# A change to a kernel

A Trainium2 kernel in raw Bass. Each change is traced through the code before it is run; then its result is given, and at the end why.

## The inputs

From the reference program:

~~~python
D_MODEL = 1024
BATCH = 1
SEQ = 1024
DEPTH = 1
CHUNK = 64
RET_HEADS = 8
RET_DQK = 64
RET_DV = 128
SB_HEADS = 8
SB_DH = 64
SB_BLOCK = 128
D_FF = 4 * D_MODEL
ROPE_BASE = 10000.0
EPS = 1e-6
RET_QK = RET_HEADS * RET_DQK
RET_V = RET_HEADS * RET_DV
SB_W = SB_HEADS * SB_DH
IN_SPLITS = (RET_QK, RET_QK, RET_V, RET_V, SB_W, SB_W, SB_W, D_MODEL, D_MODEL)
D_IN = 2 * RET_QK + 2 * RET_V + 3 * SB_W + 2 * D_MODEL
kernel_name = "hybrid_retention_stickbreaking_block"
_drawn_inputs = setup_inputs
def setup_inputs(seed: int = 0) -> dict:
    key = jax.random.key(seed)
    ks = jax.random.split(key, 18)
    nrm = jax.random.normal
    f32 = jnp.float32
    x = nrm(ks[0], (BATCH, SEQ, D_MODEL), f32)
    c = nrm(ks[1], (BATCH, D_MODEL), f32)
    offset = jax.random.randint(ks[2], (BATCH, 1), 0, 256, dtype=jnp.int32) * CHUNK
    positions = (offset + jnp.arange(SEQ, dtype=jnp.int32)[None, :]).astype(jnp.int32)
    ada_w = nrm(ks[3], (DEPTH, D_MODEL, 6 * D_MODEL), f32) * D_MODEL ** -0.5
    ada_b = 0.01 * nrm(ks[4], (DEPTH, 6 * D_MODEL), f32)
    pre_mix_g = 1.0 + 0.02 * nrm(ks[5], (DEPTH, D_MODEL), f32)
    post_mix_g = 1.0 + 0.02 * nrm(ks[6], (DEPTH, D_MODEL), f32)
    pre_ffn_g = 1.0 + 0.02 * nrm(ks[7], (DEPTH, D_MODEL), f32)
    post_ffn_g = 1.0 + 0.02 * nrm(ks[8], (DEPTH, D_MODEL), f32)
    w_in = nrm(ks[9], (DEPTH, D_MODEL, D_IN), f32) * D_MODEL ** -0.5
    ret_gn_g = 1.0 + 0.02 * nrm(ks[10], (DEPTH, RET_V), f32)
    w_ret_branch = nrm(ks[11], (DEPTH, RET_V, D_MODEL), f32) * RET_V ** -0.5
    w_sb_branch = nrm(ks[12], (DEPTH, SB_W, D_MODEL), f32) * SB_W ** -0.5
    w_out = nrm(ks[13], (DEPTH, D_MODEL, D_MODEL), f32) * D_MODEL ** -0.5
    w_ff1 = nrm(ks[14], (DEPTH, D_MODEL, D_FF), f32) * D_MODEL ** -0.5
    w_ff2 = nrm(ks[15], (DEPTH, D_FF, D_MODEL), f32) * D_FF ** -0.5
    return {"x": x, "c": c, "positions": positions, "ada_w": ada_w, "ada_b": ada_b,
            "pre_mix_g": pre_mix_g, "post_mix_g": post_mix_g, "pre_ffn_g": pre_ffn_g,
            "post_ffn_g": post_ffn_g, "w_in": w_in, "ret_gn_g": ret_gn_g,
            "w_ret_branch": w_ret_branch, "w_sb_branch": w_sb_branch, "w_out": w_out,
            "w_ff1": w_ff1, "w_ff2": w_ff2}
def setup_inputs(seed=0):
    import zlib
    import numpy as np
    out = dict(_drawn_inputs(seed))
    spreads = {}
    factors = {'ada_b': 3.199,
     'pre_mix_g': 3.441,
     'post_mix_g': 4.805,
     'pre_ffn_g': 53.121,
     'post_ffn_g': 81.11,
     'ret_gn_g': 60.729}
    for name, (base, spread) in spreads.items():
        noise = np.random.default_rng([zlib.crc32(name.encode()), seed]).standard_normal(out[name].shape)
        drawn = base * np.exp(spread * noise) if base else spread * noise
        out[name] = __import__('jax').numpy.asarray(drawn.astype(out[name].dtype))
    for name, factor in factors.items():
        out[name] = (out[name] * factor).astype(out[name].dtype)
    return out
~~~

## The kernel

This version passes the check below. Parts that the changes do not touch are left out, as marked.

~~~python
import math
from contextlib import ExitStack
import numpy as np
import concourse.bass as bass
from concourse import mybir
P = 128
D = 1024
S = 1024
T = S // P
KC = D // P
HALF = 512
CHUNK = 64
RET_HEADS, RET_DK, RET_DV = 8, 64, 128
SB_DH = 64
EPS = 1e-6
IN_SPLITS = (512, 512, 1024, 1024, 512, 512, 512, D, D)
PIECE = 2048
RAW = PIECE // 2
STICK_G, STICK_TILES = 2, 16
GATE_G, GATE_TILES = 2, 16
RET_G, RET_TILES = 4, 20
MERGE_G, MERGE_TILES = 4, 8
OUT_G, OUT_TILES = 8, 4
FF_G, FF_TILES = 8, 36
FF_UNITS, FF_PRODS, FF_EVS = 11, 7, 32
PC_STICK = 0
PC_GATE = PC_STICK + 3 * STICK_G
PC_RET = PC_GATE + 3 * GATE_G
PC_MERGE = PC_RET + 3 * RET_G
PC_OUT = PC_MERGE + 2 * MERGE_G
PC_FF = PC_OUT + OUT_G
PIECES = PC_FF + 4 * FF_G
TL_STICK = 1
TL_GATE = TL_STICK + STICK_G * STICK_TILES
TL_RET = TL_GATE + GATE_G * GATE_TILES
TL_MERGE = TL_RET + RET_G * RET_TILES
TL_OUT = TL_MERGE + MERGE_G * MERGE_TILES
TL_FF = TL_OUT + OUT_G * OUT_TILES
EA_STICK = 0
EA_GATE = EA_STICK + 16 * STICK_G
EA_RET = EA_GATE + 8 * GATE_G
EA_MERGE = EA_RET + 8 * RET_G
EA_OUT = EA_MERGE + 4 * MERGE_G
EA_FF = EA_OUT + OUT_TILES * OUT_G
EV_GATE = 0
EV_RET = EV_GATE + 8 * GATE_G
EV_MERGE = EV_RET + 12 * RET_G
ADA_V = 8
RAW_STICK = 0
RAW_STICK_IT = 6
RAW_GATE = RAW_STICK + STICK_G * RAW_STICK_IT
RAW_RET = RAW_GATE + 6 * GATE_G
RAW_MERGE = RAW_RET + 6 * RET_G
RAW_OUT = RAW_MERGE + 4 * MERGE_G
RAW_FF = RAW_OUT + 2 * OUT_G
C_C, C_PREMIX, C_PREFFN, C_ADAB, C_GN = 0, 8, 16, 24, 72
C_KDEC, C_ROW2, C_ROW, C_CHUNK, C_FREQ, C_END = 80, 88, 96, 104, 108, 140
MIX = [(c, slice(0, S)) for c in range(6)] + [(c, slice(th * HALF, (th + 1) * HALF)) for th in range(2) for c in (6, 7)]
UNITS = tuple(u for i in range(T) for u in ([(i, 0, i + 1, True)] if i < 4 else [(i, i - 3, i + 1, True), (i, 0, i - 3, False)]))
N_UNITS = len(UNITS)
ALL_UNITS = 4 * N_UNITS
FIRST_UNIT = tuple(k for k, u in enumerate(UNITS) if u[3])
LAST_UNIT = tuple(k for k, u in enumerate(UNITS) if u[1] == 0)
STICK_TILE = ([("q", 0, 0), ("k", 0, 0)] +
# ... lines 65 to 68 left out
TILE_AT = {t: n for n, t in enumerate(STICK_TILE)}
SLOT_FREE = {TILE_AT["k", 0, 1]: 2, TILE_AT["v", 0, 7]: 3, TILE_AT["k", 1, 1]: 4, TILE_AT["k", 2, 1]: 5, TILE_AT["v", 1, 7]: 6, TILE_AT["k", 3, 1]: 7}
LOW_AFTER = tuple(sum(t[0] in "qk" for t in STICK_TILE[:n]) for n in range(len(STICK_TILE) + 1))
STICK_BESIDE = {
# ... lines 73 to 80 left out
CHUNKS_AFTER = {1: (8, 9, 10), 2: (11, 12, 13), 3: (14, 15)}
ADA_PE = (2, 10)
ADA_RING = 3
ADA_ORDER = (1, 0, 2, 4, 3, 5)
TT = ((0, 0), (1, 0), (0, 1), (1, 1))
P1, P4, P6, P5, P7, P3, P2 = range(7)
P_FSLOT = (0, 1, 2, 0, 1, 2, 0)
P_WSLOT = (0, 1, 2, 3, 0, 1, 2)
H_ORDER = ((0, 0), (0, 1), (1, 0), (1, 1), (2, 0), (2, 1), (3, 1), (3, 0))
H_TOKENS = tuple((c, th) for th in range(2) for c in range(4))
C_FREE = (28 - FF_TILES, 32 - FF_TILES, 0, 24 - FF_TILES)
W_FREE = (2, 4, 6, 8, 12, 16, 20)
W_FREE_TOKENS = (5, 6, 7, 8, 12, 16, 20)
F_FREE = (0, 28 - FF_TILES, 32 - FF_TILES, 12, 16, 20, 24)
E_P1, E_P4, E_P6, E_P5, E_P7, E_P3, E_P2 = 0, 4, 8, 12, 16, 24, 28
class Steps:
    def __init__(self, eng, sem):
        self.eng, self.sem, self.n, self.add = eng, sem, 0, None
    def __call__(self, instruction):
        self.n += 1
        instruction.then_inc(self.sem, 1)
        self.eng.wait_ge(self.sem, self.n if self.add is None else self.add + self.n)
    def enter(self, it, per):
        self.add, self.first, self.per = it * per, self.n, per
    def leave(self, turns):
        assert self.n - self.first == self.per, (self.n - self.first, self.per)
        self.n, self.add = self.first + turns * self.per, None
def build_block(nc, x, wstream, ada, ada_rows, smalls, pos, ident, maskd, dprime, adab, postg, out, m1_dram, mods, x2_dram):
    f32, f32r, bf16, i32 = mybir.dt.float32, mybir.dt.float32r, mybir.dt.bfloat16, mybir.dt.int32
    ALU, ACT = mybir.AluOpType, mybir.ActivationFunctionType
    ds = bass.ds
    ctx = ExitStack()
    with ctx:
        def sem(name):
            return ctx.enter_context(nc.semaphore(name))
        def sb(name, shape, dt, c=ctx):
            return c.enter_context(nc.sbuf_tensor(name, shape, dt))
# ... lines 118 to 158 left out
        with ExitStack() as c:
# ... lines 160 to 167 left out
            uu = sb("uu", [P, 2, 2, HALF + 8], f32, c)
            id_b = sb("id_b", [P, P], bf16, c)
            msk_b = sb("msk_b", [P, P], bf16, c)
            ada_r = sb("ada_r", [P, ADA_RING, RAW], f32, c)
        with ExitStack() as c:
# ... lines 173 to 206 left out
        def halves(ap):
            return ap.rearrange("p (a n) -> p a n", a=2)
        gT = qkT[:, :, :].rearrange("p (h a) n -> p h (a n)", h=2)
        ps = ctx.enter_context(nc.psum_tensor("ps", [P, 8, HALF], f32))
# ... lines 211 to 215 left out
        def chunk_bank(u):
            return ps[:, 2 + u % 6 if u < 8 else 4 + (u - 8) % 3, :]
        def x_slot(i):
            return xs[:, (i + 4) % T, :]
        def ada_bank(v, hv):
            return px[0:1, (0, 2, 0, 0)[v] + hv, :]
        def qk_bank(t):
            return ps[:, (6, 7, 0, 1, 2, 3, 6, 7)[t], 0:256]
        def tile_bank(n):
            return ps[:, n, :] if n < 2 else ps[:, 3, :] if n % 2 == 0 else ps[:, 7, :]
        def z_bank(x, w):
            return ps[:, x % 3, 0:w]
        smalls_in, masks_in, n1_recip, x_rows_in, c_ready = sem("smalls_in"), sem("masks_in"), sem("n1_recip"), [sem(f"x_rows_in{n}") for n in range(6)], sem("c_ready")
# ... lines 229 to 231 left out
        gemm_done = sem("gemm_done")
        ev_act, ev_dve = sem("ev_act"), sem("ev_dve")
# ... lines 234 to 239 left out
        ada_in = [sem(f"ada_in{n}") for n in range(ADA_V + 1)]
        qk_low, ada_half = sem("qk_low"), sem("ada_half")
        z_done, sg_done, scan_done, a_done = sem("z_done"), sem("sg_done"), sem("scan_done"), sem("a_done")
        at_tr, at_ready, av_done = sem("at_tr"), sem("at_ready"), sem("av_done")
        sbt_ready, sbt_split, pad_set = sem("sbt_ready"), sem("sbt_split"), sem("pad_set")
# ... lines 245 to 262 left out
        def _(sp):
            def load(src, slot, after):
                if after is not None:
                    sp.wait_ge(*after)
                sp.dma_start(raw[:, slot, :], src).then_inc(raw_full[slot], 16)
            xv = x.rearrange("(t p) d -> p t d", p=P)
            def x_load(n, lo, hi):
                sp.dma_start(xs[:, (lo + 4) % T:(hi + 3) % T + 1, :], xv[:, lo:hi, :]).then_inc(x_rows_in[n], 16)
            def ada_load(n, lo, hi):
                sp.dma_start(ada_s[:, lo:hi, :], ada[lo:hi, :, :].rearrange("k p n -> p k n")).then_inc(ada_in[n], 16)
# ... lines 273 to 282 left out
            def piece_in(n):
                for h in range(2):
                    load(wstream[2 * n + h, :, :], h, (w_split, 4 * n + 2 * h - 2))
            def ada_rows_in(lo, hi):
                for m in range(lo, hi):
                    if m >= ADA_RING:
                        sp.wait_ge(ada_acc, m - ADA_RING + 1)
                    sp.dma_start(ada_r[:, m % ADA_RING, :], ada_rows[m, :, :]).then_inc(ada_row_in[m % ADA_RING], 16)
# ... lines 291 to 308 left out
            def unit(g, j):
                return wstream[ds(2 * PC_FF + 8 * g + j, 1), :, :].rearrange("a p n -> (a p) n")
            def ff_second(g, b, after):
                sp.wait_ge(*after)
                sp.dma_start(w2[:, b, :], unit(g, 4 + b)).then_inc(w2_in[b], 16)
# ... lines 314 to 335 left out
        def _(pool):
            def piece(n, use, slot, free):
                if free is not None:
                    pool.wait_ge(gemm_done, free)
                for h in range(2):
                    part = slice(h * RAW, (h + 1) * RAW)
                    pool.wait_ge(raw_full[h], 16 * use)
                    nc.gpsimd.tensor_tensor(w_hi[:, slot, part], raw[:, h, :], zero[:, 0:1].broadcast_to([P, RAW]), ALU.add).then_inc(w_split, 1)
                    pool.wait_ge(w_split, 4 * n + 2 * h + 1)
                    nc.gpsimd.tensor_tensor(w_lo[:, slot, part], raw[:, h, :], w_hi[:, slot, part].bitcast(f32),
                                            ALU.subtract).then_inc(w_split, 1)
# ... lines 347 to 372 left out
            def add(out_, in0, in1, op):
                return nc.gpsimd.tensor_tensor(out_, in0, in1, op)
            def low(g, u, slot, src):
                pool.wait_ge(ff_whi, FF_UNITS * g + u + 1)
                add(w_lo4[:, slot, :], src, w_hi4[:, slot, :].bitcast(f32), ALU.subtract).then_inc(ff_wlo, 1)
            def ff_group(g):
# ... lines 379 to 387 left out
                add(t2, b22, b11, ALU.subtract).then_inc(ff_t, 1)
                if not first:
                    pool.wait_ge(ff_lo, FF_PRODS * g)
                pool.wait_ge(w2_in[2], 16 * g + 16)
# ... lines 392 to 415 left out
            low(FF_G - 1, 7, 3, b22)
        @block.tensor
        def _(pe):
            def tile(outp, lhs, rhs, chunks, sem=gemm_done, ready=None):
                for k in range(chunks):
                    if ready:
                        pe.wait_ge(*ready(k))
                    (lh, ll), (rh, rl) = lhs(k), rhs(k)
                    nc.tensor.matmul(outp, lh, rh, start=(k == 0), stop=False)
                    nc.tensor.matmul(outp, lh, rl, start=False, stop=False)
                    last = nc.tensor.matmul(outp, ll, rh, start=False, stop=(k == chunks - 1))
                last.then_inc(sem, 1)
            def piece_T(n, slot, xh, xl, free, banks=pg, chunks=KC, cols=256, order=TT, after=None):
                pe.wait_ge(w_split, 4 * n + 4)
                for j, (m, th) in enumerate(order):
                    if free(j) is not None:
                        pe.wait_ge(*free(j))
                    tile(banks[:, j % 4, :],
                         lambda k: tuple(w[:, slot, k * cols + m * P:k * cols + (m + 1) * P] for w in (w_hi, w_lo)),
                         lambda k: (xh[:, k, th * HALF:(th + 1) * HALF], xl[:, k, th * HALF:(th + 1) * HALF]),
                         chunks)
                    if after:
                        after(j)
            def piece_N(n, slot, xh, xl, free, chunks=KC, cols=256, after=None, tiles=range(T), bank=lambda t: pg[:, t % 4, 0:256], ready=None):
                pe.wait_ge(w_split, 4 * n + 4)
                for t in tiles:
                    if free(t) is not None:
                        pe.wait_ge(*free(t))
                    tile(bank(t),
                         lambda k: (xh[:, k, t * P:(t + 1) * P], xl[:, k, t * P:(t + 1) * P]),
                         lambda k: tuple(w[:, slot, k * cols:(k + 1) * cols] for w in (w_hi, w_lo)),
                         chunks, ready=ready if t == tiles[0] else None)
                    if after:
                        after(t)
            pe.sem_inc(gemm_done, 1)
            pe.wait_ge(masks_in, 32)
            pe.wait_ge(dve_own, 1)
            def x_transposed(u):
                th, c = divmod(u, KC)
                if u in (0, 8):
                    pe.wait_ge(n1_x, 4 * (th + 1))
                if u in (6, 7):
                    pe.wait_ge(n1_split, 2 * (u - 5))
                if u >= 11:
                    pe.wait_ge(n1_split, 2 * (u - 2))
                for q in range(4):
                    last = nc.tensor.transpose(chunk_bank(u)[:, q * P:(q + 1) * P],
                                               x_slot(4 * th + q)[:, c * P:(c + 1) * P], id_f[:, :])
                last.then_inc(n1_tr, 1)
            def ada_columns(v, rows_, vector, start, stop):
                for c in range(KC):
                    last = nc.tensor.matmul(ps[:, 0, v * KC + c:v * KC + c + 1], rows_[:, c * P:(c + 1) * P], vector,
                                            start=(start and c == 0), stop=stop, skip_group_check=True)
                return last
            def ada_slice(n):
                v, k = divmod(n, ADA_V)
                if n == 2:
                    pe.wait_ge(c_ready, 2)
                pe.wait_ge(ada_in[n // 2 if n < 15 else 8], 16)
                return ada_columns(v, ada_s[:, n, :], silu_c[:, k:k + 1], n == 2, False)
            def ada_summed(v):
                pe.wait_ge(ada_sum, 7 if v == 0 else 14)
                return ada_columns(v, sg[:, v, :, :].rearrange("p h n -> p (h n)"), ones[:, 0:1], False, True)
            ada_slice(2)
            for u in range(6):
                x_transposed(u)
            ada_summed(0)
            ada_slice(10)
            ada_summed(1).then_inc(ada_mm, 1)
            def passes(outp, hi, lo, r_hi_, r_lo_, start, stop):
                nc.tensor.matmul(outp, hi, r_hi_, start=start, stop=False)
                nc.tensor.matmul(outp, hi, r_lo_, start=False, stop=False)
                return nc.tensor.matmul(outp, lo, r_hi_, start=False, stop=stop)
            def scores(U):
                G, k = divmod(U, N_UNITS)
                i, b0, b1, diagonal = UNITS[k]
                w = (b1 - b0) * P
                if k in (0, 4):
                    pe.wait_ge(qk_low, LOW_AFTER[TILE_AT["k", G, k // 4] + 1])
                if U:
                    pe.wait_ge(sg_done, 4 * U - 2)
                hi, lo = qk_hi[G % 2], qk_lo[G % 2]
                for n, (a, b) in enumerate(((hi, hi), (lo, hi), (hi, lo))):
                    for h in range(2):
                        rows_ = slice(64 * h, 64 * h + 64)
                        last = nc.tensor.matmul(z_bank(2 * U + h, w), a[rows_, 0, i * P:(i + 1) * P], b[rows_, 1, b0 * P:b1 * P],
                                                start=(n == 0), stop=(n == 2 and not diagonal))
                        if n == 2 and not diagonal:
                            last.then_inc(z_done, 1)
                if diagonal:
                    for h in range(2):
                        nc.tensor.matmul(z_bank(2 * U + h, w)[:, w - P:w], id_b[:, :], msk_b[:, :], start=False, stop=True).then_inc(z_done, 1)
            def weights_transposed(U):
                _, b0, b1, _ = UNITS[U % N_UNITS]
                pe.wait_ge(a_done, U + 1)
                if U:
                    pe.wait_ge(at_ready, U)
                for n in range(2 * (b1 - b0)):
                    h, b = divmod(n, b1 - b0)
                    for r in range(2):
                        part = slice(64 * r, 64 * r + 64)
                        last = nc.tensor.transpose(px[:, r, 64 * n:64 * n + 64], sg[part, U % 2, h, b * P:(b + 1) * P], id_f[part, part])
                        if n == 2 * (b1 - b0) - 1:
                            last.then_inc(at_tr, 1)
            def times_v(U):
                G, k = divmod(U, N_UNITS)
                i, b0, b1, _ = UNITS[k]
                g, sub = divmod(G, 2)
                I = T * G + i
                pe.wait_ge(at_ready, U + 1)
                if sub == 0 and k in FIRST_UNIT:
                    pe.wait_ge(ev_act, EA_STICK + TILE_AT["v", g, i] + 1)
                if k in FIRST_UNIT and I:
                    pe.wait_ge(sbt_ready, I)
                for b in range(b0, b1):
                    for h in range(2):
                        half = slice(h * SB_DH, (h + 1) * SB_DH)
                        last = nc.tensor.matmul(px[half, 2, 0:P].rearrange("p (r q) -> p r q", r=2), vs[:, g, b, sub, half],
                                                aT[:, :, 64 * (h * (b1 - b0) + b - b0):64 * (h * (b1 - b0) + b - b0) + 64],
                                                start=(k in FIRST_UNIT and b == b0), stop=(k in LAST_UNIT and b == b1 - 1))
                if k in LAST_UNIT:
                    last.then_inc(av_done, 1)
            def stick_tile(n, k0=0, k1=KC):
                kind, at, tok = STICK_TILE[n]
                piece = 3 * (at // 2) + 2 * (at % 2) if kind in "qk" else 3 * at + 1 if kind == "v" else PC_GATE
                slot = piece % 2
                if k0 == 0:
                    pe.wait_ge(w_split, 4 * piece + 4)
                    if n >= 4:
                        pe.wait_ge(*((ev_act, EA_STICK + n - 1) if STICK_TILE[n - 2][0] in "va" else (qk_low, LOW_AFTER[n - 1])))
                for k in range(k0, k1):
                    if kind == "v":
                        l, r_ = ((a[:, k, tok * P:(tok + 1) * P] for a in (a_hi, a_lo)), (w[:, slot, k * 256:(k + 1) * 256] for w in (w_hi, w_lo)))
                    else:
                        m, th = ("qk".index(kind), tok) if kind in "qk" else TT[tok]
                        l, r_ = ((w[:, slot, k * 256 + m * P:k * 256 + (m + 1) * P] for w in (w_hi, w_lo)),
                                 (a[:, k, th * HALF:(th + 1) * HALF] for a in (a_hi, a_lo)))
                    last = passes(tile_bank(n)[:, 0:256 if kind == "v" else HALF], *l, *r_, k == 0, k == KC - 1)
                if k1 == KC:
                    last.then_inc(gemm_done, 1)
            def gate_tile(j):
                m, th = TT[j]
                pe.wait_ge(w_split, 4 * (PC_GATE + 1) + 4)
                if j < 3:
                    pe.wait_ge(sg_done, 4 * ALL_UNITS - 4 + 2 * j)
                else:
                    pe.wait_ge(ev_act, EA_GATE + 3)
                tile(pg[:, j, :], lambda k: tuple(w[:, 1, k * 256 + m * P:k * 256 + (m + 1) * P] for w in (w_hi, w_lo)),
                     lambda k: tuple(a[:, k, th * HALF:(th + 1) * HALF] for a in (a_hi, a_lo)), KC)
            for k in range(KC):
                pe.wait_ge(n1_split, 2 * (k + 1))
                stick_tile(0, k, k + 1)
                stick_tile(1, k, k + 1)
                if k < 2:
                    x_transposed(6 + k)
            for u in CHUNKS_AFTER[1]:
                x_transposed(u)
            for U in range(ALL_UNITS + 2):
                if U == 2:
                    pe.wait_ge(n1_split, 32)
                if U >= 2:
                    weights_transposed(U - 2)
                if U < ALL_UNITS:
                    scores(U)
                for n, k0, k1 in STICK_BESIDE.get(U, ()):
                    stick_tile(n, k0, k1)
                    for u in CHUNKS_AFTER.get(n, ()):
                        x_transposed(u)
                if U >= ALL_UNITS:
                    gate_tile(U - ALL_UNITS)
                if U >= 2:
                    times_v(U - 2)
            def ada_row(v):
                pe.wait_ge(ada_acc, 8 * v + 8)
                if v == 3:
                    pe.wait_ge(ada_ev, 2 + 2 * v)
                for hv in range(2):
                    last = nc.tensor.matmul(ada_bank(v, hv), ones[:, 0:1], acc[:, v, hv, :], start=True, stop=True)
                last.then_inc(ada_mm, 1)
            for g in range(GATE_G):
                ea, ev = EA_GATE + 8 * g, EV_GATE + 8 * g
                n = PC_GATE + 3 * g
                if g:
                    piece_T(n, g % 2, a_hi, a_lo, lambda j: (ev_dve, ev - 3 + j))
                    ada_row(1)
                    piece_T(n + 1, 1 - g % 2, a_hi, a_lo, lambda j: (ev_act, ea + j + 1))
                    ada_row(2)
                else:
                    gate_tile(2)
                    gate_tile(3)
                    pe.wait_ge(sbt_split, 8)
                piece_T(n + 2, g % 2, sbt_hi, sbt_lo, lambda j: (ev_act, ea + j + 5) if j < 4 else (ev_dve, ev + j - 3),
                        chunks=4, cols=HALF, order=tuple((m, th) for m in range(4) for th in range(2)))
                ada_row(3 * g)
            def ret_group(g, sub, it):
                ea, ev = EA_RET + 8 * g, EV_RET + 12 * g
                n = PC_RET + 3 * g
                def qk_transposed(i):
                    pe.wait_ge(rot_done, 8 * g + i + 1)
                    if i >= 2:
                        pe.wait_ge(qkT_ready, 8 * g + i - 1)
                    for m in range(2):
                        last = nc.tensor.transpose(px[:, i % 2, m * P:(m + 1) * P], qk[:, i, m * P:(m + 1) * P], id_f[:, :])
                    last.then_inc(qk_tr, 1)
                def before(t):
                    if g and t < 3:
                        for u in ((0, 1), (2,), (3,))[t]:
                            r_transposed(g - 1, u)
                piece_N(n, sub, a_hi, a_lo, lambda t: None if t < 2 else (ev_dve, ev - 5 + t) if t < 6 else (ev_dve, ev + t - 5),
                        after=before, bank=qk_bank)
                piece_N(n + 1, 1 - sub, a_hi, a_lo,
                        lambda t: (ev_dve, ev + 3 + t) if t < 4 else (ev_act, ea + t - 3), after=qk_transposed)
                def scores(i):
                    pe.wait_ge(qkT_ready, 8 * g + (8 if i == 0 else i + 1))
                    for h in range(2):
                        last = nc.tensor.matmul(s_banks[:, h, :], qkT[64 * h:64 * h + 64, i, P:2 * P],
                                                qkT[64 * h:64 * h + 64, i, 0:P], start=True, stop=True)
                    last.then_inc(s_done, 1)
                def g_steps(lo, hi):
                    for step in range(lo, hi):
                        (m, th), k = TT[step // KC], step % KC
                        out_ = pg[:, step // KC, :]
                        (wh, wl), (xh, xl) = ((a[:, sub, k * 256 + m * P:k * 256 + (m + 1) * P] for a in (w_hi, w_lo)),
                                              (a[:, k, th * HALF:(th + 1) * HALF] for a in (a_hi, a_lo)))
                        nc.tensor.matmul(out_, wh, xh, start=(k == 0), stop=False)
                        nc.tensor.matmul(out_, wh, xl, start=False, stop=False)
                        last = nc.tensor.matmul(out_, wl, xh, start=False, stop=(k == KC - 1))
                        if k == KC - 1:
                            last.then_inc(gemm_done, 1)
# ... lines 645 to 647 left out
                for i in range(T):
                    if i < T - 1:
                        pe.wait_ge(kdec_done, 8 * g + i + 1)
                        if i:
                            pe.wait_ge(state_done, 7 * g + i)
                        nc.tensor.matmul(kv_bank, qk[:, i, P:2 * P], vr[:, i, :], start=True, stop=True).then_inc(kv_done, 1)
                    g_steps(3 * i, 3 * i + 1)
                    pe.wait_ge(st_ready, 8 * g + i + 1)
# ... lines 656 to 658 left out
                    for h in range(2):
                        e = slice(h * RET_DV, (h + 1) * RET_DV)
                        last = nc.tensor.matmul(o_banks[:, h, :], st_sb[:, i % 2, h, :], vr[:, i, e], start=True, stop=(i == 0))
                    if i:
                        for h in range(2):
                            e = slice(h * RET_DV, (h + 1) * RET_DV)
                            last = nc.tensor.matmul(o_banks[:, h, :], qkT[64 * h:64 * h + 64, i, 0:P],
                                                    state[64 * h:64 * h + 64, (i - 1) % 2, e], start=False, stop=True)
                    last.then_inc(o_done, 1)
                    if i < T - 1:
# ... lines 669 to 672 left out
            def r_transposed(g, u):
                th, h = divmod(u, 2)
                pe.wait_ge(rnorm_done, 16 * g + 8 * (th + 1))
                if u >= 2:
                    pe.wait_ge(r_gated, 4 * g + u - 1)
                for q in range(4):
                    last = nc.tensor.transpose(px[:, u % 2, q * P:(q + 1) * P],
                                               qk[:, 4 * th + q, h * P:(h + 1) * P], id_f[:, :])
                last.then_inc(r_tr, 1)
            for g in range(RET_G):
                ret_group(g, g % 2, g // 2)
            def last_r(j):
                for u in ((0, 1), (2,), (3,), ())[j]:
                    r_transposed(RET_G - 1, u)
# ... lines 687 to 692 left out
            def h2_transposed(u):
                th, c = divmod(u, KC)
                pe.wait_ge(n2_x, 4 * (th + 1))
                if u >= 4:
                    pe.wait_ge(n2_split, 2 * (u - 3))
                for q in range(4):
                    src = xb[:, q, c * P:(c + 1) * P] if th else x_lo[:, 2 * q + c // 4, (c % 4) * P:(c % 4 + 1) * P]
                    last = nc.tensor.transpose(px[:, u % 4, q * P:(q + 1) * P], src, id_f[:, :])
                last.then_inc(n2_tr, 1)
            for p in range(OUT_G):
                if p == 4:
                    pe.wait_ge(mix_lo, 10)
                def after(t):
                    idx = 4 * p + t % 4 - 24
                    if 0 <= idx < 4:
                        h2_transposed(2 * idx)
                        h2_transposed(2 * idx + 1)
# ... lines 710 to 713 left out
            def weight_half(slot, c):
                return tuple(w[:, slot, c * HALF:(c + 1) * HALF] for w in (w_hi4, w_lo4))
            def hidden_half(slot, c, t):
                return tuple(f[:, slot, c, t * P:(t + 1) * P] for f in (f_hi, f_lo))
            def ff_hidden(g, order):
                for j, (c, th) in enumerate(order):
                    pe.wait_ge(ff_wlo, FF_UNITS * g + c + 1)
                    if j >= 4 or isinstance(g, int) and g == 0:
                        pe.wait_ge(ev_act, EA_FF + 8 * g + j - 3)
                    else:
                        pe.wait_ge(ff_ev, FF_EVS * g - FF_EVS + E_P3 + j + 1)
                    tile(pg[:, j % 4, :],
                         lambda k: tuple(w[:, c, k * P:(k + 1) * P] for w in (w_hi4, w_lo4)),
                         lambda k: tuple(r_[:, k, th * HALF:(th + 1) * HALF] for r_ in (r_hi, r_lo)), KC,
                         ready=(lambda k: (n2_split, 4 * j + 2 * k + 2)) if isinstance(g, int) and g == 0 and j % 4 == 0 else None)
                    if isinstance(g, int) and g == 0 and j in (2, 3):
                        for u in range(4 * j, 4 * j + 4):
                            h2_transposed(u)
            def product(g, i, banks, start, free):
                pe.wait_ge(ff_wlo, FF_UNITS * g + 4 + i + 1)
                pe.wait_ge(ff_lo, FF_PRODS * g + i + 1)
                for t in range(4):
                    if free(t) is not None:
                        pe.wait_ge(*free(t))
                    for c in range(2):
                        (fh, fl), (wh, wl) = hidden_half(P_FSLOT[i], c, t), weight_half(P_WSLOT[i], c)
                        nc.tensor.matmul(banks[:, t, :], fh, wh, start=(start and c == 0), stop=False, skip_group_check=not start)
                        nc.tensor.matmul(banks[:, t, :], fh, wl, start=False, stop=False, skip_group_check=not start)
                        last = nc.tensor.matmul(banks[:, t, :], fl, wh, start=False, stop=(c == 1), skip_group_check=not start)
                    last.then_inc(gemm_done, 1)
            def ff_group(g):
                ea, ev = EA_FF + 8 * g, FF_EVS * g
                first = isinstance(g, int)
                ff_hidden(g, H_TOKENS if first else H_ORDER)
                product(g, P1, px, True, lambda t: None if first else (ff_ev, ev - FF_EVS + E_P2 + t + 1))
                product(g, P4, pg, True, lambda t: (ev_act, ea + 4 + t + 1))
                product(g, P6, px, False, lambda t: (ff_ev, ev + E_P1 + t + 1))
                product(g, P5, pg, True, lambda t: (ff_ev, ev + E_P4 + t + 1))
                product(g, P7, px, False, lambda t: (ff_ev, ev + E_P6 + t + 1))
                product(g, P3, pg, False, lambda t: (ff_ev, ev + E_P5 + t + 1))
                product(g, P2, px, True, lambda t: (ff_ev, ev + E_P7 + 2 * t + 2))
            def ff_last(g):
                ev = FF_EVS * g
                ff_hidden(g, H_TOKENS)
                for n in range(16):
# ... lines 759 to 766 left out
                    for k in range(4):
                        b, c = divmod(k, 2)
                        if t in (0, 4) and c == 0:
                            pe.wait_ge(ff_lo, FF_PRODS * g + t // 4 * 2 + b + 1)
                        if n < 2 and c == 0:
                            pe.wait_ge(ff_wlo, FF_UNITS * g + 4 + 2 * d + b + 1)
                        if t < 4:
# ... lines 774 to 778 left out
                        wh, wl = weight_half(2 * d + b, c)
                        nc.tensor.matmul(bank, fh, wh, start=(k == 0), stop=False)
                        nc.tensor.matmul(bank, fh, wl, start=False, stop=False)
                        last = nc.tensor.matmul(bank, fl, wh, start=False, stop=(k == 3))
                    last.then_inc(gemm_done, 1)
            ff_group(0)
# ... lines 785 to 788 left out
        def _(act):
# ... lines 790 to 795 left out
            def piece_high(n, h):
                act.wait_ge(raw_full[h], 16 * (n + 1))
                nc.scalar.activation(w_hi[:, n % 2, h * RAW:(h + 1) * RAW], raw[:, h, :], ACT.Copy).then_inc(stick_whi, 1)
            piece_high(0, 0)
            piece_high(0, 1)
            def square_x(i):
                if i in (0, 2) or i >= 4:
                    act.wait_ge(x_rows_in[i // 2 if i < 4 else i - 2], 16)
                own(nc.scalar.activation(sq[:, :], x_slot(i), ACT.Square, scale=D ** -0.5, accum_out=tiny[:, i:i + 1]))
            def root_x(th):
                nc.scalar.activation(tiny[:, 16 + 4 * th:20 + 4 * th], tiny[:, 4 * th:4 * th + 4], ACT.Sqrt,
                                     bias=tiny[:, 91:92]).then_inc(n1_root, 1)
            def scale_x(u):
                c = u % KC
                act.wait_ge(n1_tr, u + 1)
                nc.scalar.activation(chunk_bank(u), chunk_bank(u), ACT.Identity, bias=shift1[:, c:c + 1],
                                     scale=scale1[:, c:c + 1]).then_inc(n1_sc, 1)
# ... lines 813 to 829 left out
            def high(n):
                kind, at, tok = STICK_TILE[n]
                bank = tile_bank(n)
                act.wait_ge(gemm_done, TL_STICK + n + 1)
                if kind == "v":
                    nc.scalar.activation(vs[:, at, tok, :, :].rearrange("p a d -> p (a d)"), bank[:, 0:256], ACT.Copy).then_inc(ev_act, 1)
                elif kind == "a":
                    m, th = TT[tok]
                    nc.scalar.activation(m1s[:, m, th * HALF:(th + 1) * HALF], bank, ACT.Sigmoid).then_inc(ev_act, 1)
                else:
                    nc.scalar.activation(qk_hi[at % 2][:, "qk".index(kind), tok * HALF:(tok + 1) * HALF], bank, ACT.Copy,
                                         scale=SB_DH ** -0.5 if kind == "q" else 1.0).then_inc(ev_act, 1)
# ... lines 842 to 844 left out
            for u in CHUNKS_AFTER[1]:
                scale_x(u)
            for U in range(ALL_UNITS + 3):
                if U >= 3 and (U - 3) % N_UNITS in LAST_UNIT:
                    G, k = divmod(U - 3, N_UNITS)
                    i = UNITS[k][0]
                    act.wait_ge(av_done, T * G + i + 1)
                    nc.scalar.activation(sbt_f[:, G, i * P:(i + 1) * P], px[:, 2, 0:P], ACT.Copy).then_inc(sbt_ready, 1)
                if 2 <= U < ALL_UNITS + 2:
                    _, b0, b1, _ = UNITS[(U - 2) % N_UNITS]
                    w = (b1 - b0) * P
                    act.wait_ge(at_tr, 2 * (U - 1))
                    nc.scalar.activation(aT[:, :, 0:w], px[:, 0:2, 0:w], ACT.Copy).then_inc(at_ready, 1)
                if U < ALL_UNITS:
                    _, b0, b1, _ = UNITS[U % N_UNITS]
                    w = (b1 - b0) * P
                    for h in range(2):
                        z = z_bank(2 * U + h, w)
                        act.wait_ge(z_done, 2 * U + h + 1)
                        nc.scalar.activation(uu[:, U % 2, h, HALF - w:HALF], z, ACT.Sigmoid, scale=-1.0).then_inc(sg_done, 1)
                        nc.scalar.activation(sg[:, U % 2, h, 0:w], z, ACT.Sigmoid).then_inc(sg_done, 1)
                if late is not None:
                    piece_high(late, 1)
                    late = None
# ... lines 869 to 876 left out
            def row_out(v):
                act.wait_ge(ada_mm, 1 + v + 1)
                for hv in range(2):
                    nc.scalar.activation(acc[0:1, v, hv, :], ada_bank(v, hv), ACT.Copy).then_inc(ada_ev, 1)
                act.wait_ge(ada_ev, 2 + 2 * v + 2)
                act.dma_start(mods[v:v + 1, :], acc[0:1, v, :, :].rearrange("p a n -> p (a n)")).then_inc(mods_out, 16)
            for g in range(GATE_G):
                for j in range(8):
                    if g == 0 and j < 4:
                        continue
                    m, th = TT[j % 4]
                    act.wait_ge(gemm_done, TL_GATE + GATE_TILES * g + j + 1)
                    nc.scalar.activation(m1s[:, 4 * g + 2 * (j // 4) + m, th * HALF:(th + 1) * HALF],
                                         pg[:, j % 4, :], ACT.Sigmoid).then_inc(ev_act, 1)
                    if g and j in (3, 7):
                        row_out(1 + j // 4)
                row_out(3 * g)
# ... lines 894 to 945 left out
            def root_mean_square(src, mean, root, sem, squares=scratch):
                own(nc.scalar.activation(squares, src, ACT.Square, scale=D ** -0.5, accum_out=mean))
                nc.scalar.activation(root, mean, ACT.Sqrt, bias=tiny[:, 91:92]).then_inc(sem, 1)
            def square_y(t):
                act.wait_ge(ev_act, EA_OUT + (16 if t < 4 else 29 + t - 4))
                root_mean_square(y[:, t, :], tiny[:, t:t + 1], tiny[:, 16 + t:17 + t], y_root)
            def square_x2(t):
                act.wait_ge(x2_ready, t + 1)
                act.dma_start(x2_dram[:, t, :], y[:, t, :]).then_inc(x2_out, 16)
                root_mean_square(y[:, t, :], tiny[:, 8 + t:9 + t], tiny[:, 24 + t:25 + t], x2_root)
            def scale_h2(u):
                c = u % KC
                act.wait_ge(n2_tr, u + 1)
                nc.scalar.activation(px[:, u % 4, :], px[:, u % 4, :], ACT.Identity, bias=shift2[:, c:c + 1],
                                     scale=scale2[:, c:c + 1]).then_inc(n2_sc, 1)
            def out_high(j, h):
                act.wait_ge(raw_full[h], 16 * (RAW_OUT // 2 + j + 1))
                act.wait_ge(gemm_done, TL_OUT + OUT_TILES * (j - 1))
                nc.scalar.activation(w_hi[:, j % 2, h * RAW:(h + 1) * RAW], raw[:, h, :], ACT.Copy).then_inc(out_whi, 1)
            def ff_high(c):
                act.wait_ge(raw_full[c % 2], 16 * (RAW_FF // 2 + c // 2 + 1))
                act.wait_ge(gemm_done, TL_FF - 4 if c < 2 else TL_FF)
                nc.scalar.activation(w_hi4[:, c, :], raw[:, c % 2, :], ACT.Copy).then_inc(ff_whi, 1)
            act.wait_ge(cols_ready, 1)
            for e in range(OUT_TILES * OUT_G):
# ... lines 971 to 982 left out
                if 2 <= idx < 6:
                    square_x2(idx - 2)
                if 15 <= e < 25 and e % 4 in (3, 0):
                    out_high((e + 1) // 4 + 1, 0 if e % 4 == 3 else 1)
                if e in (27, 28):
# ... lines 988 to 1005 left out
            def w_high(slot, src, free, *ready):
                act.wait_ge(*ready)
                act.wait_ge(gemm_done, free)
                nc.scalar.activation(w_hi4[:, slot, :], src, ACT.Copy).then_inc(ff_whi, 1)
            def w_first(g, c):
                w_high(c, raw[:, c % 2, :], TL_FF + FF_TILES * g + C_FREE[c], raw_full[c % 2], 16 * (RAW_FF // 2 + c // 2 + 1) + 32 * g)
            def hidden(g, order, j):
                c, th = order[j]
                part = hid[:, c, th * HALF:(th + 1) * HALF]
                act.wait_ge(gemm_done, TL_FF + FF_TILES * g + j + 1)
                nc.scalar.activation(part, pg[:, j % 4, :], ACT.Relu).then_inc(ev_act, 1)
                act.wait_ge(ev_act, EA_FF + 8 * g + j + 1)
                nc.scalar.activation(part, part, ACT.Square).then_inc(ff_sq, 1)
            def ff_group(g):
                tl, first = TL_FF + FF_TILES * g, isinstance(g, int)
                order = H_TOKENS if first else H_ORDER
                def w_second(i, src, *ready):
                    w_high(P_WSLOT[i], src, tl + (W_FREE_TOKENS if first else W_FREE)[i], *ready)
                def f_high(i, src, *ready):
                    act.wait_ge(*ready)
                    act.wait_ge(gemm_done, tl + F_FREE[i])
                    nc.scalar.activation(f_hi[:, P_FSLOT[i], :, :], src, ACT.Copy).then_inc(ff_hi, 1)
                if not first:
                    w_first(g, 2)
                    w_first(g, 3)
# ... lines 1031 to 1066 left out
                def f_high(dst, src, free, sq):
                    act.wait_ge(ff_sq, 8 * g + sq)
                    act.wait_ge(gemm_done, free)
                    nc.scalar.activation(dst, src, ACT.Copy).then_inc(ff_hi, 1)
# ... lines 1071 to 1100 left out
        def _(dve):
            own = Steps(dve, dve_own)
            V = nc.vector
# ... lines 1104 to 1131 left out
            def recip_x(th):
                dve.wait_ge(n1_root, th + 1)
                V.reciprocal(tiny[:, 24 + 4 * th:28 + 4 * th], tiny[:, 16 + 4 * th:20 + 4 * th]).then_inc(n1_recip, 1)
# ... lines 1135 to 1154 left out
            def split_x(u):
                th, c = divmod(u, KC)
                cols = slice(th * HALF, (th + 1) * HALF)
                dve.wait_ge(n1_sc, u + 1)
                V.tensor_copy(a_hi[:, c, cols], chunk_bank(u)).then_inc(n1_split, 1)
                dve.wait_ge(n1_split, 2 * u + 1)
                V.tensor_tensor(a_lo[:, c, cols], chunk_bank(u), a_hi[:, c, cols].bitcast(f32), ALU.subtract).then_inc(n1_split, 1)
# ... lines 1162 to 1167 left out
            def low(n):
                kind, at, tok = STICK_TILE[n]
                m, cols = "qk".index(kind), slice(tok * HALF, (tok + 1) * HALF)
                dve.wait_ge(ev_act, EA_STICK + n + 1)
                V.scalar_tensor_tensor(qk_lo[at % 2][:, m, cols], tile_bank(n), 1.0 if m else SB_DH ** -0.5,
                                       qk_hi[at % 2][:, m, cols].bitcast(f32), ALU.mult, ALU.subtract).then_inc(qk_low, 1)
            low(0)
            low(1)
# ... lines 1176 to 1178 left out
            for U in range(ALL_UNITS):
# ... lines 1180 to 1188 left out
                for h in range(2):
                    run = uu[:, slot, h, HALF - w:HALF if diagonal else HALF + 1][:, ::-1]
                    dve.wait_ge(sg_done, 4 * U + 2 * h + 1)
                    V.tensor_tensor_scan(run, run, run, 1.0, ALU.mult, ALU.bypass).then_inc(scan_done, 1)
                dve.wait_ge(scan_done, 2 * U + 2)
                if k not in LAST_UNIT:
                    V.tensor_copy(uu[:, 1, :, HALF:HALF + 1], uu[:, 0, :, 0:1]).then_inc(pad_set, 1)
                    pads += 1
                dve.wait_ge(sg_done, 4 * U + 4)
                V.tensor_tensor(sg[:, slot, :, 0:w], sg[:, slot, :, 0:w], uu[:, slot, :, HALF - w + 1:HALF + 1], ALU.mult).then_inc(a_done, 1)
                for n, _, k1 in STICK_BESIDE.get(U, ()):
# ... lines 1200 to 1208 left out
            def ada_step(m):
# ... lines 1210 to 1212 left out
                for e in range(2):
# ... lines 1214 to 1223 left out
                    last.then_inc((ada_half, ada_acc)[e], 1)
            dve.wait_ge(at_tr, 2 * ALL_UNITS)
            for g in range(GATE_G):
                for m in range(12, 28) if g else range(4):
# ... lines 1228 to 1239 left out
                def psum4(i):
                    return qk_bank(i).rearrange("p (a h d) -> p a h d", a=4, h=2)
# ... lines 1242 to 1262 left out
                def stats(i):
                    dve.wait_ge(o_copied, 8 * g + i + 1)
                    for h in range(2):
                        last = V.bn_stats(st6[:, h, i, :], qk[:, i, h * P:(h + 1) * P])
                    return last
# ... lines 1268 to 1312 left out
                def low(u):
                    th, h = divmod(u, 2)
                    cols = slice(th * HALF, (th + 1) * HALF)
                    dve.wait_ge(r_hi_done, 4 * g + u + 1)
                    hi, lo = (t[:, ds(2 * g + h, 1), cols].rearrange("p a n -> p (a n)") for t in (r_hi, r_lo))
                    V.tensor_tensor(lo, wide[:, u % 2, :], hi.bitcast(f32), ALU.subtract).then_inc(r_lo_done, 1)
# ... lines 1319 to 1336 left out
            def merge(g, after=None):
                for j in range(4):
                    m, th = TT[j]
                    cols = slice(th * HALF, (th + 1) * HALF)
                    dst = m1[:, 2 * g + m, cols] if isinstance(g, int) else m1[:, ds(2 * g + m, 1), cols].rearrange("p a n -> p (a n)")
                    dve.wait_ge(gemm_done, TL_MERGE + MERGE_TILES * g + 4 + j + 1)
                    dve.wait_ge(ev_act, EA_MERGE + 4 * g + j + 1)
                    V.tensor_tensor(gate[:, j % 2, :], px[:, j, :], gate[:, j % 2, :], ALU.mult).then_inc(ev_dve, 1)
                    dve.wait_ge(ev_dve, EV_MERGE + 4 * g + j + 1)
                    V.tensor_tensor(dst, dst, gate[:, j % 2, :], ALU.add).then_inc(gl_mm, 1)
                    if after:
                        after(j)
            def split_mixed(lo, hi):
                for u in range(lo, hi):
                    c, cols = MIX[u]
                    dve.wait_ge(mix_hi, u + 1)
                    V.tensor_tensor(a_lo[:, c, cols], m1[:, c, cols], a_hi[:, c, cols].bitcast(f32), ALU.subtract).then_inc(mix_lo, 1)
# ... lines 1354 to 1365 left out
            def x_tile(t):
                return x_lo[:, 2 * t:2 * t + 2, :] if t < 4 else x_hi[:, 2 * t - 8:2 * t - 6, :] if t < 7 else halves(xb[:, 3, :])
            def add_y(t):
                dve.wait_ge(y_root, t + 1)
                own(V.reciprocal(tiny[:, 32 + t:33 + t], tiny[:, 16 + t:17 + t]))
                own(V.scalar_tensor_tensor(halves(y[:, t, :]), halves(y[:, t, :]), tiny[:, 32 + t:33 + t], gtg1, ALU.mult, ALU.mult))
                if t in (0, 4, 7):
                    dve.wait_ge(*{0: (x_in[0], 64), 4: (x_in[1], 48), 7: (x_in[2], 16)}[t])
                V.tensor_tensor(halves(y[:, t, :]), halves(y[:, t, :]), x_tile(t), ALU.add).then_inc(x2_ready, 1)
            def norm_x2(t):
                dve.wait_ge(x2_root, t + 1)
                dve.wait_ge(x2_ready, t + 1)
                own(V.reciprocal(tiny[:, 40 + t:41 + t], tiny[:, 24 + t:25 + t]))
                if t == 4:
                    dve.wait_ge(gemm_done, TL_FF)
                V.tensor_scalar(halves(xb[:, t - 4, :]) if t >= 4 else x_tile(t), halves(y[:, t, :]),
                                tiny[:, 40 + t:41 + t], None, ALU.mult).then_inc(n2_x, 1)
            def split_h2(u):
                th, c = divmod(u, KC)
                cols = slice(th * HALF, (th + 1) * HALF)
                dve.wait_ge(n2_sc, u + 1)
                V.tensor_copy(r_hi[:, c, cols], px[:, u % 4, :]).then_inc(n2_split, 1)
                dve.wait_ge(n2_split, 2 * u + 1)
                V.tensor_tensor(r_lo[:, c, cols], px[:, u % 4, :], r_hi[:, c, cols].bitcast(f32), ALU.subtract).then_inc(n2_split, 1)
# ... lines 1390 to 1394 left out
            def second_gate_row():
                dve.wait_ge(rows2_in, 48)
                own(V.tensor_tensor(gtg2[:, :], gtg2[:, :], adab2, ALU.add))
                V.tensor_tensor(gtg2[:, :], gtg2[:, :], postg2, ALU.mult).then_inc(gtg2_ready, 1)
                dve.wait_ge(gtg2_ready, 1)
            def finish(t):
                dve.wait_ge(fin_root, t + 1)
                own(V.reciprocal(tiny[:, 32 + t:33 + t], tiny[:, 16 + t:17 + t]))
                own(V.scalar_tensor_tensor(y[:, t, :], y[:, t, :], tiny[:, 32 + t:33 + t], gtg2[:, :], ALU.mult, ALU.mult))
                if t == 0:
                    dve.wait_ge(fin_x2, 32)
                V.tensor_tensor(y[:, t, :], y[:, t, :], rl_f[:, t, :], ALU.add).then_inc(fin_ready, 1)
# ... lines 1407 to 1409 left out
                def f_low(i, src):
                    dve.wait_ge(ff_hi, FF_PRODS * g + i + 1)
                    V.tensor_tensor(f_lo[:, P_FSLOT[i], :, :], src, f_hi[:, P_FSLOT[i], :, :].bitcast(f32), ALU.subtract).then_inc(ff_lo, 1)
                def evict(i, t, bank, th, d, op, before):
                    dst = y[:, 4 * th + t, d * HALF:(d + 1) * HALF]
                    dve.wait_ge(gemm_done, tl + 8 + 4 * i + t + 1)
                    if first and before == ev:
                        if op == ALU.subtract:
                            V.tensor_scalar(dst, bank, -1.0, None, ALU.mult).then_inc(ff_ev, 1)
                        else:
                            V.tensor_copy(dst, bank).then_inc(ff_ev, 1)
                        return
                    dve.wait_ge(ff_ev, before)
                    V.tensor_tensor(dst, dst, bank, op).then_inc(ff_ev, 1)
# ... lines 1424 to 1479 left out
    def tall(w, *cols):
        block = np.concatenate([w[:, a:a + n] for a, n in cols], axis=1)
        return block.reshape(KC, P, 256).transpose(1, 0, 2).reshape(P, PIECE)
    def flat(w, row, col):
        return w[row:row + HALF, col:col + HALF].reshape(4, P, HALF).transpose(1, 0, 2).reshape(P, PIECE)
    ps = []
# ... lines 1486 to 1518 left out
def kernel(x, c, positions, ada_w, ada_b, pre_mix_g, post_mix_g, pre_ffn_g, post_ffn_g,
# ... lines 1520 to 1522 left out
    A = lambda a: np.asarray(a)
# ... lines 1524 to 1547 left out
    args = [nc.dram_tensor(k, v.shape, mybir.dt.from_np(v.dtype), kind="ExternalInput").ap() for k, v in ins.items()]
    args.append(nc.dram_tensor("out", (S, D), mybir.dt.float32, kind="ExternalOutput").ap())
    for name, shape in (("m1_dram", (P, KC, S)), ("mods", (4, D)), ("x2_dram", (P, T, D))):
        args.append(nc.dram_tensor(name, shape, mybir.dt.float32).ap())
# ... lines 1552 to 1555 left out
~~~

## The check

Each version is built for the chip and then run in the instruction-level simulator with its race detector on. The run must end, and the outputs must be finite and agree with the reference within bounds. A version can fail by a data race, a semaphore race, a deadlock, NaN or inf, wrong values, a read of memory that it has not written, or a refusal by the build. The simulator fills memory that was never written with NaN and refuses most reads of bytes that still belong to an earlier tile. The race detector takes semaphore waits and drains, with what follows from them, as order. Queue order serves between TensorE's matmuls and transposes, except in the row-tile case below; on another engine it does not order a compute instruction's write after an earlier compute instruction's read, whatever the distance. It also counts as data races, when nothing orders them, two engines on one PSUM bank and 32-partition quadrant, reads included; two matmuls from different row tiles of one tiling mode into one bank and quadrant; and two Pool instructions in which different Q7 cores both read or both write the same 16 partitions, the cores being counted from each operand's start partition. A wait on an engine's compute instruction covers its earlier compute instructions. Most reads of SBUF or PSUM bytes last written under another tensor's name are refused, padding included.

## Change 1, to the kernel above

~~~diff
--- before.py
+++ after.py
@@ -492,19 +492,26 @@
                 w = (b1 - b0) * P
                 if k in (0, 4):
                     pe.wait_ge(qk_low, LOW_AFTER[TILE_AT["k", G, k // 4] + 1])
-                if U:
+                if U and not diagonal:
                     pe.wait_ge(sg_done, 4 * U - 2)
                 hi, lo = qk_hi[G % 2], qk_lo[G % 2]
                 for n, (a, b) in enumerate(((hi, hi), (lo, hi), (hi, lo))):
                     for h in range(2):
                         rows_ = slice(64 * h, 64 * h + 64)
                         last = nc.tensor.matmul(z_bank(2 * U + h, w), a[rows_, 0, i * P:(i + 1) * P], b[rows_, 1, b0 * P:b1 * P],
-                                                start=(n == 0), stop=(n == 2 and not diagonal))
-                        if n == 2 and not diagonal:
+                                                start=(n == 0 and not diagonal), stop=(n == 2), skip_group_check=diagonal)
+                        if n == 2:
                             last.then_inc(z_done, 1)
+            def mask_first(U):
+                _, b0, b1, diagonal = UNITS[U % N_UNITS]
+                w = (b1 - b0) * P
                 if diagonal:
+                    if U:
+                        pe.wait_ge(sg_done, 4 * U - 2)
+                    else:
+                        pe.wait_ge(qk_low, LOW_AFTER[TILE_AT["k", 0, 0] + 1])
                     for h in range(2):
-                        nc.tensor.matmul(z_bank(2 * U + h, w)[:, w - P:w], id_b[:, :], msk_b[:, :], start=False, stop=True).then_inc(z_done, 1)
+                        nc.tensor.matmul(z_bank(2 * U + h, w)[:, w - P:w], id_b[:, :], msk_b[:, :], start=True, stop=False, skip_group_check=True)
             def weights_transposed(U):
                 _, b0, b1, _ = UNITS[U % N_UNITS]
                 pe.wait_ge(a_done, U + 1)
@@ -570,6 +577,7 @@
                     x_transposed(6 + k)
             for u in CHUNKS_AFTER[1]:
                 x_transposed(u)
+            mask_first(0)
             for U in range(ALL_UNITS + 2):
                 if U == 2:
                     pe.wait_ge(n1_split, 32)
@@ -583,6 +591,8 @@
                         x_transposed(u)
                 if U >= ALL_UNITS:
                     gate_tile(U - ALL_UNITS)
+                if U + 1 < ALL_UNITS:
+                    mask_first(U + 1)
                 if U >= 2:
                     times_v(U - 2)
             def ada_row(v):
~~~

### Trace

1. The diff, hunk by hunk.
 - In `scores`, the `sg_done` wait is kept only for non-diagonal units. Score matmuls of diagonal units get `start=False` throughout, `stop=(n == 2)` and `skip_group_check=True`. `z_done` now comes from the n == 2 matmul for every unit.
 - The mask matmul moves into `mask_first(U)`, with `start=True, stop=False`, its own `sg_done` wait, or a `qk_low` wait when U is 0. It writes columns `w - P:w` of two z banks (ps banks 0 to 2).
 - `mask_first(0)` is called before the unit loop.
 - `mask_first(U + 1)` is called in trip U, after the stick tiles and before `times_v(U - 2)`.

2. Accumulation bits. Take unit 2, UNITS[2] = (2, 0, 3, True), w = 384. The mask writes columns 256:384 with start. Then the score matmuls write 0:384 without start. Question: do columns 0:256 add onto an older unit's scores? The Trainium skill's PSUM page says that a `first_mm` matmul clears the bits of the whole 2 KiB bank on every quadrant it writes. It adds that a matmul without the flag overwrites where the bit is clear and adds where it is set. The mask's output spans 128 partitions, so all four quadrants are cleared, and then bits are set on 256:384 only. The (hi, hi) matmul overwrites 0:256 and adds on 256:384, and the (lo, hi) and (hi, lo) matmuls add everywhere. The result is scores plus mask, as before. For U = 0, w = 128 and the mask covers all the columns. For w = 512 (unit (4, 1, 5, True)) the mask covers 384:512 and the bank is exactly full.

3. Does anything touch those bits between the mask and its scores? After `mask_first(U + 1)` PE issues `times_v(U - 2)`, which writes `px[half, 2, ...]`. Trip U + 1 then issues `weights_transposed(U - 1)` on `px[:, r, ...]`, then `scores(U + 1)`. The definition of `px` is left out. `times_v` and the transposes already ran while z banks held live scores awaiting ACT, and a px overlapping banks 0 to 2 would have destroyed them. Stick tiles (banks 3 and 7 for n >= 2) and chunks 11 to 15 (banks 4 to 6) precede the mask in the trip. `gate_tile(0)` runs at U = ALL_UNITS, after all masks are consumed. Nothing lands in the gap.

4. Bank release. `z_bank(x, w)` is bank x % 3. Unit U has banks 2U % 3 and (2U+1) % 3, and unit U + 1 has (2U+2) % 3 and 2U % 3.
 - U = 0 uses banks 0 and 1, unit 1 uses 2 and 0, and unit 2 uses 1 and 2.
 - `mask_first(1)` waits sg_done >= 2, which is both sigmoids of unit 0, head 0, the readers of bank 0.
 - `mask_first(2)` waits 6: unit 1 head 0 on bank 2 has been read, and so has unit 0 head 1 on bank 1 (count 4).
 - For the last unit, N = 4 * N_UNITS, the call sits in trip N - 2 and waits 4(N - 1) - 2, head 0 of unit N - 2. UNITS[-1] is non-diagonal, so no mask is issued and `scores` does that wait itself.
 
 Only the ACT sigmoids read z, and each head's two increments follow its reads. The release count is therefore the one that the bank rotation needs.

5. First use of banks 0, 1 and 2. `stick_tile(0)` and `stick_tile(1)` fill banks 0 and 1, which `high` and DVE's `low(0)`, `low(1)` read. `mask_first(0)` waits `qk_low` >= LOW_AFTER[TILE_AT["k",0,0] + 1] = LOW_AFTER[2] = 2. `low(n)` itself waits `ev_act` n + 1, so both readers are done. Bank 2 last held chunk 6, whose split is 14 in `n1_split`. PE waits up to 16 in the k loop, before any mask. These banks are free.

6. Who writes `id_b` and `msk_b`, and is that covered for the earlier read? The writing lines are left out. The old first mask matmul came after `scores(0)`, whose only additional wait was that same `qk_low` 2. `mask_first(0)` carries the same wait at the same queue position, less six matmuls. The order against the writer rests on the same semaphores.

7. `z_done` counts. A diagonal unit used to give two increments from two mask matmuls, and now gives two from the n == 2 matmuls, h = 0 then h = 1. ACT waits 2U + h + 1. For U = 3 the counts are 7 and 8. The increment sits on the last matmul into that bank, and the mask is earlier on the queue. The TensorE page states that matmuls complete in program order.

8. Row tiles. Scores with h = 0 contract partitions 0:64, and h = 1 contracts 64:128. Within one unit the two heads have different banks, so they never share one there. The mask is a K = 128 matmul, not a row tile of the 64-row mode, so the collision rule of "one tiling mode" does not pair it with the scores. Question: is a full matmul followed by a half-row matmul in one bank ordered? The kernel already put a full mask after half-row scores in one bank with no wait; only the direction is swapped, and in-order completion covers both directions. Reuse of a bank by the other head's row tile still has the `sg_done` wait in between, now ahead of the mask.

9. Deadlock from the earlier wait. `mask_first(U + 1)` blocks PE until ACT finishes head 0 of unit U, with `times_v(U - 2)` still behind it. ACT trip U first waits `av_done` for unit U - 3, issued by PE in trip U - 1. Next comes `at_tr` 2(U - 1), issued by `weights_transposed(U - 2)` early in trip U, and then `z_done` 2U + 1 from `scores(U)`. For U = 5: av for unit 2 was issued in trip 4, at_tr 8 from `weights_transposed(3)` and z_done 11 from `scores(5)`, all in front of the mask. Tiles beside earlier trips, for which ACT's left-out lines may wait, are also in front. For trip 1, PE waits sg_done 6 before `n1_split` 32, and the chunk transposes ACT could be serving are already issued. No printed wait closes a cycle.

10. Group check and values. `skip_group_check` is already used by `ada_columns`, with start on one column range and later matmuls without start on others of the bank. The operands of the mask matmul are unchanged. On unmasked entries the mask presumably adds zero, and the added term is the same as before. On masked entries only the order of an fp32 sum changes, under a sigmoid that saturates. No NaN source is added.

11. Weighing. The riskiest new access is the start-flagged mask write into a z bank one unit early. It is closed by `pe.wait_ge(sg_done, 4 * U - 2)` in `mask_first`, and its partial width is closed by the whole-bank clearing of the bits. No printed line yields a failure, so a pass is forecast; the residual risk is in the left-out lines and the group check.

Verdict before the run: it passes the check (chance of passing: 90 in 100).

### Result

The version passed the check. It also gave the right result on a Trainium2 chip.

## Why change 1 passed

A near version failed with a data race:

~~~text
PsumBankConflict: PSUM bank conflict (core 0): PE WRITE(ps) and the earlier Activation READ(ps) both use PSUM bank 0, partitions 0-31, and nothing orders them: the earlier instruction is Activation instruction #32 and engine PE is only synchronized with Activation instructions through #31.
Prior Instruction I-9233 : ACT Activation wait:S[gemm_done]>=2 out=[dt.float32r@qk_hi0_set:[[2048, 128], [1, 512]]] in=[dt.float32@ps_set:[[4096, 128], [1, 512]], 0, 0.125, 0] func=ActivationFunctionType.Copy  update:S[ev_act]++1
[cut]
~~~

From that version to this one:

~~~diff
--- before.py
+++ after.py
@@ -509,4 +509,6 @@
                     if U:
                         pe.wait_ge(sg_done, 4 * U - 2)
+                    else:
+                        pe.wait_ge(qk_low, LOW_AFTER[TILE_AT["k", 0, 0] + 1])
                     for h in range(2):
                         nc.tensor.matmul(z_bank(2 * U + h, w)[:, w - P:w], id_b[:, :], msk_b[:, :], start=True, stop=False, skip_group_check=True)
~~~

`mask_first(0)` is the weak place. It puts a `start=True` write into bank 0 (h = 0) and bank 1 (h = 1) ahead of `scores(0)`, whose `qk_low` wait used to stand in front of every unit 0 write. Those banks hold stick tiles 0 and 1 (`tile_bank(n)` for n < 2), which ACT's `high` and DVE's `low` read.

The `else` branch closes this: `pe.wait_ge(qk_low, LOW_AFTER[TILE_AT["k", 0, 0] + 1])` waits for 2. `low(0)` and `low(1)` wait for `ev_act` 1 and 2 first, so both readers are covered.

The near version lacks exactly that branch. Its message names a PE write to `ps`, bank 0, against an ACT read: a Copy with scale 0.125 into `qk_hi0`, waiting `gemm_done>=2`. That is `high(0)`, since `TL_STICK + 0 + 1` is 2. The PE instruction is not named; it is likely the h = 0 mask matmul.

Two rules decide the case. The PSUM page and the check forbid two engines on one bank and quadrant unordered. For the values, the PSUM page says a `first_mm` matmul clears the bits of the whole bank on the quadrants written, so narrow masks still let the scores overwrite the other columns. Later masks are held by `sg_done`, 4U - 2.

The trace in hindsight. The forecast was right. Step 5 decided it: the first use of banks 0 and 1 is held by `qk_low` 2, and the near version's conflict is what that wait prevents. Steps 2 and 4 closed the bits and the later bank releases.

One false detail, in step 4: the call in trip N - 2 "waits 4(N - 1) - 2". The last unit is (7, 0, 4, False), so `mask_first` waits for nothing there; the step's closing words agree.

Step 3 on `px`, step 6 on the writers of `id_b` and `msk_b`, and step 9 on the chunk transposes beside early trips rest on left-out lines. Step 10's "presumably adds zero" is a guess. The check and the chip run settle that none of these breaks the result.

To carry over. When a PSUM write is moved ahead of code that carried a wait, trace the first trip separately: name the bank's previous accesses by other engines and check that a wait still in front of the moved write covers them. A loop's usual release wait may be skipped there, as `if U:` skips it here.
